# A change to a kernel

A Trainium2 kernel in Tile. Each change is traced through the code before it is run; then its result is given, and at the end why.

## The inputs

From the reference program:

~~~python
D_MODEL = 1024
BATCH = 1
SEQ = 256
DEPTH = 2
DEC_BATCH = 8
DEC_SEQ = 1
PAST_LEN = 256
PAGE_SIZE = 128
HEAD_DIM = 64
D_SB = D_MODEL // 2
D_RWKV = D_MODEL // 2
N_HEADS_SB = D_SB // HEAD_DIM
N_HEADS_RWKV = D_RWKV // HEAD_DIM
RANK_DECAY = D_MODEL // 16
RANK_ICLR = D_MODEL // 16
RANK_GATE = D_MODEL // 8
SB_COLS = 3 * D_SB
RWKV_SPLITS = [D_RWKV, 2 * D_RWKV, 3 * D_RWKV, 3 * D_RWKV + RANK_DECAY, 3 * D_RWKV + RANK_DECAY + RANK_ICLR]
RWKV_COLS = 3 * D_RWKV + RANK_DECAY + RANK_ICLR + RANK_GATE
IN_COLS = SB_COLS + RWKV_COLS
Q_BLOCK = 128
SB_BIAS_LO = -7.0
SB_BIAS_HI = -4.0
S5_GROUP = 16
S5_GROUPS = D_MODEL // S5_GROUP
S5_STATE = 64
D_FF = ((8 * D_MODEL // 3 + 127) // 128) * 128
N_EVEN = (DEPTH + 1) // 2
N_ODD = DEPTH // 2
DN_ALPHA = (2.0 * DEPTH) ** 0.25
DN_BETA = (8.0 * DEPTH) ** -0.25
LN_EPS = 1e-5
GN_EPS = 64e-5
kernel_name = 'hybrid_sb_rwkv7_s5_macaron_deepnorm_step'
_first_inputs = setup_inputs
_narrow_inputs = setup_inputs
~~~

The reference program's inputs, by name, type and shape:

~~~text
x_prompt: float32 [1, 256, 1024]
x_sample: float32 [8, 1, 1024]
cache_k_sb: float32 [1, 20, 128, 8, 64]
cache_v_sb: float32 [1, 20, 128, 8, 64]
page_table: int32 [8, 2]
state_wkv: float32 [1, 8, 8, 64, 64]
state_shift: float32 [1, 8, 1792]
state_s5: float32 [1, 8, 64, 64, 2]
ln_g: float32 [2, 3, 1024]
ln_b: float32 [2, 3, 1024]
ffn1_wg: float32 [2, 1024, 2816]
ffn1_wu: float32 [2, 1024, 2816]
ffn1_wd: float32 [2, 2816, 1024]
ffn2_wg: float32 [2, 1024, 2816]
ffn2_wu: float32 [2, 1024, 2816]
ffn2_wd: float32 [2, 2816, 1024]
w_in_even: float32 [1, 1024, 3328]
w_out_even: float32 [1, 1024, 1024]
sb_bias: float32 [1, 8]
mu_shift: float32 [1, 1792]
w0: float32 [1, 512]
w_w2: float32 [1, 64, 512]
a0: float32 [1, 512]
w_a2: float32 [1, 64, 512]
w_g2: float32 [1, 128, 512]
k_k: float32 [1, 512]
k_a: float32 [1, 512]
r_k: float32 [1, 8, 64]
gn_g: float32 [1, 512]
gn_b: float32 [1, 512]
lam_re: float32 [1, 64, 64]
lam_im: float32 [1, 64, 64]
log_dt: float32 [1, 64]
b_re: float32 [1, 64, 64, 16]
b_im: float32 [1, 64, 64, 16]
c_re: float32 [1, 64, 16, 64]
c_im: float32 [1, 64, 16, 64]
d_skip: float32 [1, 1024]
w_glu_out: float32 [1, 1024, 1024]
w_glu_gate: float32 [1, 1024, 1024]
~~~

## The kernel

This version passes the check below. Parts that the changes do not touch are left out, as marked.

~~~python
import math
from contextlib import ExitStack, contextmanager
import numpy as np
import concourse.bass as bass
import concourse.tile as tile
from concourse import mybir
F32 = mybir.dt.float32
F32R = mybir.dt.float32r
BF16 = mybir.dt.bfloat16
I32 = mybir.dt.int32
AF = mybir.ActivationFunctionType
ALU = mybir.AluOpType
AX = mybir.AxisListType
PSUM = bass.MemoryType.PSUM
DRAM = bass.MemoryType.DRAM
NP = 256
NB = 8
NT = NP + NB
NO = NT + 2
D = 1024
KD = 8
# ... lines 22 to 39 left out
NVEC = 138
# ... lines 41 to 53 left out
NCST = C_CEN + 128
def constants():
    c = np.zeros((128, NCST), np.float32)
    p = np.arange(128)[:, None]
    f = np.arange(128)[None, :]
    c[:, C_ONES:C_ONES + 128] = 1.0 / D
    c[:, C_BONE:C_BONE + 128] = (p // 64 == f // 64)
    t = f % 64
    c[:, C_GRAM:C_GRAM + 128] = np.where(f < 64, t > p % 64, t >= p % 64)
    c[:, C_ID:C_ID + 128] = (p == f)
    c[:, C_TRI:C_TRI + 128] = -1.0 * (p >= f)
    half, b, h = p // 64, (p // 8) % 8, p % 8
    g, m, bb = f // 32, (f % 32) // 8, f % 8
    c[:, C_SEL:C_SEL + 128] = (g % 2 == half) & (b == bb) & (h == 2 * m + g // 2)
    c[:, C_ALL:C_ALL + 128] = -1.0
    for i in range(6):
        w = 2 ** i
        t = np.arange(64)[None, :]
        s = p % 64
        c[:, C_LVL + 64 * i:C_LVL + 64 * i + 64] = ((t // w) % 2 == 1) & (s // w == t // w - 1)
    c[:, C_SCAN:C_SCAN + NT] = 1.0
    c[:, C_SCAN:C_SCAN + NP:64] = 0.0
    c[:, C_SCAN + NP:C_SCAN + NT] = 0.0
    c[:, C_HEAD:C_HEAD + 8] = (p % 32 == np.arange(8)[None, :])
    f = np.arange(64)[None, :]
    c[:, C_DM:C_DM + 64] = (p % 64 == f)
    f = np.arange(128)[None, :]
    c[:, C_CEN:C_CEN + 128] = (p == f) - (p // 64 == f // 64) / 64.0
    return c
# ... lines 83 to 88 stand in the diff
        for k in range(KD):
            for m in range(G1):
                o += [(f + "_wg", layer, k, m), (f + "_wu", layer, k, m)]
    for m in range(G1 if first else 0, KF):
        o += [(f + "_wg", layer, k, m) for k in range(KD)]
# ... lines 94 to 102 left out
GG = 2
def odd_order():
    def glu(k, ms):
        return [(w, 0, k, m) for m in ms for w in ("w_glu_out", "w_glu_gate")]
    o = []
    for k in range(KD - 1):
        o += glu(k, range(GG))
    for k in range(KD - 1):
        o += glu(k, [GG])
    for k in range(KD - 1, KD):
        o += glu(k, range(GG + 1))
    for m in range(GG + 1, KD):
# ... lines 115 to 121 left out
    at, sizes = [0], [2, 4] + [2 * G1] * (KD - 1)
# ... lines 123 to 126 left out
BANKS = dict(A=2, B=3, C=1, D=2)
class Stream:
    def __init__(self, tc, dram, order, raw_p, w_p, ahead):
        self.tc, self.nc, self.dram, self.order = tc, tc.nc, dram, order
        self.raw_p, self.w_p, self.ahead = raw_p, w_p, ahead
        self.at = chunks(len(order))
# ... lines 133 to 137 left out
        self.tiles, self.raws = {}, []
        self.hold = False
        self.after = None
    def load(self, c):
# ... lines 142 to 144 left out
        with ExitStack() as e:
            if self.after:
                e.enter_context(self.tc.issue_after(self.after.ins))
            nc.sync.dma_start(out=raw[:, :w], in_=self.dram[c, :, :w])
        self.raws.append(raw)
    def split(self, c):
# ... lines 151 to 155 left out
        nc.scalar.copy(wh[:, :w], raw[:, :w])
        nc.vector.tensor_tensor(out=wl[:, :w], in0=raw[:, :w], in1=wh[:, :w], op=ALU.subtract)
        self.tiles[c] = (wh, wl)
    def take(self, key):
        assert self.order[self.pos] == key, (self.order[self.pos], key)
# ... lines 161 to 166 left out
        while self.next_split < min(c + 1 + SPLIT * (not self.hold), self.n):
# ... lines 168 to 174 left out
class Trunk:
    def __init__(self, ctx, tc, a, order):
# ... lines 177 to 183 left out
        self.dram = pool("dr", 1, space=DRAM)
        self.psum = pool("ps", 1, space=PSUM)
        self.ws = Stream(tc, a["w"], order, pool("raw", 3), pool("w", 4), 3)
        self.cst = self.const.tile([128, NCST], F32, name="cst")
        self.vec = self.const.tile([128, NVEC], F32, name="vec")
# ... lines 189 to 196 left out
        self.ones = self.cst[:, C_ONES:C_ONES + 128]
        self.ident = self.cst[:, C_ID:C_ID + 128]
    def load(self):
        nc, a = self.nc, self.a
        self.new_x()
        for k0, k1 in ((0, 1), (1, 2), (2, 4), (4, 8)):
            nc.scalar.dma_start(out=self.xn[:, k0:k1, :], in_=a["x"][:, k0:k1, :])
        nc.scalar.dma_start(out=self.vec, in_=a["vec"])
        nc.scalar.dma_start(out=self.cst, in_=a["cst"])
    def split_vec(self):
# ... lines 207 to 209 left out
        nc.vector.tensor_copy(self.gbh, self.vec[:, :96])
        nc.vector.tensor_tensor(out=self.gbl, in0=self.vec[:, :96], in1=self.gbh, op=ALU.subtract)
    def v(self, base, i=0):
        return self.vec[:, base + i:base + i + 1]
    def g(self, ln, k):
        return self.v(V_LN, (ln * KD + k) * 2)
    def b(self, ln, k):
        return self.v(V_LN, (ln * KD + k) * 2 + 1)
    def banks(self, **groups):
        self.groups = {tag: list(g) for tag, g in groups.items()}
    def ps(self, shape, name, tag="mm"):
        g = self.groups[tag].pop(0)
        self.groups[tag].append(g)
        t = self.psum.tile([128, 512], F32, tag=g, name=name, bufs=BANKS[g])
        n = int(np.prod(shape[1:]))
        t = t[:shape[0], :n]
        if len(shape) == 3:
            t = t.rearrange("p (a b) -> p a b", b=shape[2])
        elif len(shape) == 4:
            t = t.rearrange("p (a b c) -> p a b c", b=shape[2], c=shape[3])
        return t
    def block(self, ps, key, xh, xl, start, stop, full=False):
        wh, wl = self.ws.take(key)
        mm = self.nc.tensor.matmul
# ... lines 234 to 236 left out
        mm(ps, lhsT=wh, rhs=xh, start=start, stop=False)
        mm(ps, lhsT=wh, rhs=xl, start=False, stop=False)
# ... lines 239 to 248 left out
    def new_r(self, ln, raw=True, tmp=None, pool=False):
# ... lines 250 to 254 left out
        if raw:
            self.rh = self.xp.tile([128, KD, NO], F32R, tag="rh", name="rh")
            self.rl = self.xp.tile([128, KD, NO], F32R, tag="rl", name="rl")
            s = slice(ln * 16, ln * 16 + 16)
# ... lines 259 to 262 left out
    def put_r(self, ln, m, ps, base=None):
        nc = self.nc
        mm = nc.tensor.matmul
# ... lines 266 to 269 left out
        if m >= H:
            e = self.dk()
            if base is None:
                stt(out=e, in0=self.xn[:, m, :], scalar=ALPHA, in1=self.nmu, op0=ALU.mult, op1=ALU.add)
# ... lines 274 to 276 left out
        elif base is None:
            stt(out=r, in0=self.xn[:, m, :], scalar=ALPHA, in1=ps, op0=ALU.mult, op1=ALU.add)
# ... lines 279 to 282 left out
        if m == H - 1:
# ... lines 284 to 286 left out
            nc.scalar.activation(self.nmu, mu, AF.Copy, scale=-float(KD // H))
            nc.vector.scalar_tensor_tensor(out=self.acc, in0=self.nmu, scalar=float(H), in1=self.acc, op0=ALU.mult, op1=ALU.add)
        for k in () if m < H - 1 else range(H) if m < H else [m]:
# ... lines 290 to 292 left out
            if self.raw:
                last = [nc.scalar.activation(self.rh[:, k, :NT], d, AF.Copy, scale=self.g(ln, k))]
            t = self.sq if k == 0 else self.sp.tile([128, NT], F32, tag="fixt", name="sqk", bufs=3)
            last = [nc.scalar.activation(t, d, AF.Square)]
            if k == KD - 1:
                self.dl, self.var = self.ps([128, NT], "dl", "ms"), self.ps([128, NT], "var", "ms")
                for o, x, y in ((self.dl, self.acc, d), (self.var, self.sq, t)):
# ... lines 300 to 306 left out
            if self.raw:
                self.last_v = stt(out=self.rl[:, k, :NT], in0=d, scalar=self.g(ln, k), in1=self.rh[:, k, :NT],
                                  op0=ALU.mult, op1=ALU.subtract)
        return last
    def table(self, func, after):
        with self.tc.issue_after(after.ins):
            self.nc.scalar.activation(self.eps[:, 2:3], self.eps[:, 0:1], func)
    def stats(self):
# ... lines 315 to 317 left out
        nc.scalar.activation(d2, self.dl, AF.Square)
        self.rstd = self.xp.tile([128, NT], F32, tag="rstd", name="rstd")
        self.last_v = tt(out=self.rstd, in0=self.var, in1=d2, op=ALU.subtract)
        nc.scalar.activation(self.rstd, self.rstd, AF.Sqrt, bias=self.eps[:, 0:1])
        self.nmu = self.xp.tile([128, NT], F32, tag="mu", name="nmu")
        nc.scalar.activation(self.nmu, self.dl, AF.Copy, scale=-1.0)
        self.center(0, 1, nc.vector)
        nc.vector.reciprocal(out=self.rstd, in_=self.rstd)
# ... lines 326 to 332 stand in the diff
        mu = self.sp.tile([128, NT], F32, tag="h", name="mu")
        nc.scalar.copy(mu, self.dl)
        nc.scalar.activation(d2, self.dl, AF.Square)
        v = self.sp.tile([128, NT], F32, tag="fixt", name="v", bufs=3)
        r = lambda k: self.r[:, k, :]
        for k in (7, 6, 5):
            pool(out=r(k), in0=r(k), in1=mu, op=ALU.subtract)
        dve(out=v, in0=self.var, in1=d2, op=ALU.subtract)
        nc.scalar.activation(v, v, AF.Sqrt, bias=self.eps[:, 0:1])
# ... lines 342 to 357 stand in the diff
        e.tensor_tensor(out=d, in0=d, in1=self.nmu[:, None, :].to_broadcast([128, k1 - k0, NT]), op=ALU.add)
    def norm_block(self, ln, k, split=True):
        nc = self.nc
        nc.scalar.activation(self.xn[:, k, :], self.unit(k), AF.Identity, scale=self.g(ln, k), bias=self.b(ln, k))
        if split:
            self.split_block(k)
    def unit(self, k):
        t = self.r[:, k, :]
        self.nc.vector.tensor_tensor(out=t, in0=t, in1=self.rstd, op=ALU.mult)
        return t
    def split_block(self, k):
        nc = self.nc
        nc.scalar.copy(self.xh[:, k, :], self.xn[:, k, :])
        nc.vector.tensor_tensor(out=self.xl[:, k, :], in0=self.xn[:, k, :], in1=self.xh[:, k, :], op=ALU.subtract)
    def new_x(self, split=True):
        self.xn = self.xp.tile([128, KD, NT], F32, tag="xn", name="xn")
# ... lines 374 to 386 left out
    def ffn(self, layer, f, ln_in, ln_out, raw=True):
        nc = self.nc
        with ExitStack() as ctx:
            first = ln_in is None
            self.banks(mm="AABBBC", ms="D", aux="D")
# ... lines 392 to 394 left out
            raw_in = ln_in is not None
            ps = [self.ps([128, NO if raw_in else NT], f"raw{i}") for i in range(2 * G1)]
            xh, xl = (self.rh, self.rl) if raw_in else (self.xh, self.xl)
            for k in range(KD):
                if not raw_in:
                    self.split_block(k)
                for m in range(G1):
                    for i, w in enumerate(("_wg", "_wu")):
                        self.block(ps[2 * m + i], (f + w, layer, k, m), xh[:, k, :], xl[:, k, :], k == 0, k == KD - 1)
            def gate(m, pg, pu):
# ... lines 405 to 407 left out
                nc.vector.scalar_tensor_tensor(out=h, in0=sg, scalar=0.5, in1=pu, op0=ALU.mult, op1=ALU.mult)
                self.last = [nc.scalar.copy(hh[:, m, :], h), self.last_mm]
                self.last_v = nc.vector.tensor_tensor(out=hl[:, m, :], in0=h, in1=hh[:, m, :], op=ALU.subtract)
# ... lines 411 to 417 left out
            else:
                self.new_x()
                done = 0
                for m in range(G1):
# ... lines 422 to 424 left out
                    nc.scalar.activation(sg, tg, AF.Silu, bias=bg)
                    h = self.sp.tile([128, NT], F32, tag="h", name="h")
                    nc.vector.scalar_tensor_tensor(out=h, in0=tu, scalar=bu, in1=sg, op0=ALU.add, op1=ALU.mult)
                    nc.scalar.activation(hh[:, m, :], h, AF.Copy, scale=0.5)
                    nc.vector.scalar_tensor_tensor(out=hl[:, m, :], in0=h, scalar=0.5, in1=hh[:, m, :],
                                                   op0=ALU.mult, op1=ALU.subtract)
                    e = (m + 1) * KD // G1
                    for k in range(done, e):
                        self.norm_block(ln_in, k)
                    done = e
            for m in range(G1, KF):
                pg = self.ps([128, NT], "pg")
                pu = self.ps([128, NT], "pu")
                for ps, w in ((pg, "_wg"), (pu, "_wu")):
                    for k in range(KD):
                        self.block(ps, (f + w, layer, k, m), self.xh[:, k, :], self.xl[:, k, :], k == 0, k == KD - 1)
                last = gate(m, pg, pu)
# ... lines 442 to 444 left out
            self.new_r(ln_out, raw)
            for m in range(KD):
                ps = self.ps([128, NT], "pd")
                for k in range(KF):
                    self.block(ps, (f + "_wd", layer, k, m), hh[:, k, :], hl[:, k, :], k == 0, k == KF - 1)
                self.last = self.put_r(ln_out, m, ps) + [self.last_mm]
                if first:
                    self.advance()
                self.ws.hold = m == KD - 2
# ... lines 454 to 460 stand in the diff
    def even(self, ln_in, ln_out):
        with ExitStack() as ctx:
            self.rw = ctx.enter_context(self.tc.tile_pool(name="rw", bufs=1))
            self._even(ctx, ln_in, ln_out)
    def tw(self, shape, name, bufs=None, tag=None, dt=F32):
# ... lines 466 to 472 left out
    def in_proj(self, mb, ps, raw):
        nc, a = self.nc, self.a
        if raw:
            t, bias = self.fix(ps)
            src, kw = t, dict(bias=bias)
        else:
            src, kw = ps[:, :NT], {}
        if mb < WR:
            which, m = divmod(mb, 4)
            dst = (self.q_t, self.k_t, self.v_t)[which][:, m, :]
            nc.scalar.activation(dst, src, AF.Identity, scale=0.125 if which == 0 else 1.0, **kw)
# ... lines 484 to 487 left out
        nc.scalar.activation(pb[:, 1:], src, AF.Identity, **kw)
        nc.gpsimd.tensor_copy(self.sh_out[:, i, :], pb[:, NP:NP + 1 + NB])
        df = self.tw([128, NT], "df", tag="pb", bufs=4)
        nc.gpsimd.tensor_tensor(out=df[:, :NP], in0=pb[:, 0:NP], in1=pb[:, 1:NP + 1], op=ALU.subtract)
        nc.gpsimd.tensor_tensor(out=df[:, NP:], in0=self.sh_in[:, i, :], in1=pb[:, NP + 1:], op=ALU.subtract)
        if mb == WDA:
            dst = self.wda
        elif mb == WGD:
# ... lines 496 to 499 left out
    def _even(self, ctx, ln_in, ln_out):
        nc, a, cst = self.nc, self.a, self.cst
        mm = nc.tensor.matmul
        raw = ln_in is not None
        bone = cst[:, C_BONE:C_BONE + 128]
        lora = [self.page([128, 512], f"lora{i}") for i in range(2)]
        g2 = self.tw([128, 512], "g2")
        for i in range(2):
            h, o = slice(64 * i, 64 * i + 64), slice(64 - 64 * i, 128 - 64 * i)
# ... lines 509 to 524 left out
        nc.gpsimd.tensor_scalar(out=hv[:, 0:8], in0=self.vec[:, V_W0:V_W0 + 8], scalar1=0.5, scalar2=None, op0=ALU.mult)
        nc.gpsimd.tensor_scalar(out=hv[:, 8:12], in0=self.vec[:, V_KA:V_KA + 4], scalar1=0.5, scalar2=None, op0=ALU.mult)
        nc.gpsimd.tensor_scalar(out=hv[:, 12:16], in0=self.vec[:, V_KA:V_KA + 4], scalar1=-0.5, scalar2=1.0,
# ... lines 528 to 532 left out
        nc.gpsimd.tensor_scalar(out=nmb[:, 0:128], in0=cst[:, C_TRI:C_TRI + 128], scalar1=-NEG, scalar2=None, op0=ALU.mult)
# ... lines 534 to 536 left out
        self.banks(mm="A", rk="B", sa="C", at="D", ms="D")
        ps = [self.ps([128, NO], f"raw{i}", t) for i, t in enumerate(("rk", "rk", "rk", "at", "at", "mm"))]
        for k in range(KD):
            for i, mb in enumerate(FIRST_IN):
                self.block(ps[i], ("w_in_even", 0, k, mb), self.rh[:, k, :], self.rl[:, k, :], k == 0, k == KD - 1)
        self.new_x()
        for i, mb in enumerate(FIRST_IN):
            self.in_proj(mb, ps[i], True)
            if i == 1:
                for k in range(KD):
                    self.norm_block(ln_in, k)
# ... lines 548 to 551 left out
        for mb in NEXT_IN:
            next(prep, None)
            for _ in self.proj(mb):
                pass
        for _ in prep:
# ... lines 557 to 570 left out
        for i, _ in enumerate(self.rwkv_inverse()):
# ... lines 572 to 581 left out
        for _ in tokens:
            pass
        gate = self.rwkv_gate()
        for i, _ in enumerate(self.rwkv_chain(bone)):
# ... lines 586 to 593 left out
        for _ in states:
# ... lines 595 to 598 left out
        for c in range(3):
            self.split_out(self.YT, 4, slice(c * 64, c * 64 + 64))
        self.split_out(self.YT, 4, slice(192, NT))
        for _ in samples:
            next(side, None)
        for _ in side:
            pass
        self.new_r(ln_out, tmp=lambda: self.tmp([128, NT], "dk"), pool=True)
        for m in range(KD):
            self.ws.hold = m == KD - 1
# ... lines 609 to 611 left out
            self.put_r(ln_out, m, ps, self.xn[:, m, :])
        self.stats()
    def other_half(self, bone, sbb, idb, nmb):
# ... lines 615 to 627 left out
        for s in (slice(0, 128), slice(128, NP)):
# ... lines 629 to 632 left out
        self.split_out(self.q_t, 0, slice(NP, NT))
        while self.stage < 4:
            yield
        for m in range(KD):
# ... lines 637 to 641 left out
            nc.vector.scalar_tensor_tensor(out=self.xn[:, m, :], in0=self.xn[:, m, :], scalar=ALPHA, in1=ps,
# ... lines 643 to 650 left out
        ps = self.ps([128, NT], "pi")
# ... lines 652 to 661 left out
    def rwkv_first(self, lora, hv):
        nc = self.nc
        mm = nc.tensor.matmul
# ... lines 665 to 667 left out
        nc.scalar.activation(self.gd, self.gd, AF.Tanh, scale=0.5)
        nc.vector.tensor_scalar(out=self.gd, in0=self.gd, scalar1=0.5, scalar2=0.5, op0=ALU.mult, op1=ALU.add)
        self.lw, self.ti = self.slot([128, 4, NT], "lw"), self.slot([128, 4, NT], "ti")
        for m in range(4):
            pz = self.ps([128, NT], "pz", "rk")
            mm(pz, lhsT=lora[0][:, m * 128:m * 128 + 128], rhs=wa, start=True, stop=True)
            nc.scalar.activation(self.lw[:, m, :], pz, AF.Tanh, scale=0.5, bias=hv[:, m:m + 1])
            pa = self.ps([128, NT], "pa", "rk")
            mm(pa, lhsT=lora[1][:, m * 128:m * 128 + 128], rhs=wa, start=True, stop=True)
            last = nc.scalar.activation(self.ti[:, m, :], pa, AF.Tanh, scale=0.5, bias=hv[:, 4 + m:5 + m])
        with self.tc.issue_after(last.ins):
            self.tables = self.load_exp_ln()
    def rsqrt(self, o, x):
        nc = self.nc
        with self.tc.issue_after(self.tables.ins):
            nc.scalar.activation(o, x, AF.Ln)
            nc.scalar.activation(o, o, AF.Exp, scale=-0.5)
# ... lines 685 to 687 left out
    def rwkv_prep(self, hv, bone):
        nc, cst = self.nc, self.cst
        mm = nc.tensor.matmul
        E1 = self.slot([128, 4, 4, 65], "E1")
        En = self.slot([128, 4, NP], "En")
# ... lines 693 to 696 left out
        self.K = K = self.slot([128, 4, NP], "K")
        self.B = B = self.slot([128, 4, NP], "B")
        self.eC = self.tw([128, 4, 4], "eC")
        scan_mask = cst[:, C_SCAN:C_SCAN + NT]
        c4 = lambda t: t.rearrange("p (c t) -> p c t", t=64)
        yield
        for m in range(4):
            kr, lw, ti = self.kr_t[:, m, :], self.lw[:, m, :], self.ti[:, m, :]
            sq = self.tmp([128, NT], "t0")
            nc.scalar.activation(sq, kr, AF.Square, scale=self.v(V_KK, m))
# ... lines 707 to 716 left out
            with self.tc.issue_after(self.tables.ins):
                nc.scalar.activation(E1[:, m, :, 1:65], c4(cs[:, :NP]), AF.Exp, scale=-CW)
                nc.scalar.copy(self.eC[:, m, :, None], E1[:, m, :, 64:65])
                nc.scalar.activation(sv[:, m, 1, :], cs[:, NP:], AF.Exp, scale=-CW)
                nc.scalar.activation(En[:, m, :], cs[:, :NP], AF.Exp, scale=CW)
# ... lines 722 to 728 left out
            nc.vector.tensor_tensor(out=ar[:, m, :, 0, :], in0=c4(kk[:, :NP]), in1=E1[:, m, :, 0:64], op=ALU.mult)
            nc.vector.tensor_tensor(out=B[:, m, :], in0=kki[:, :NP], in1=En[:, m, :], op=ALU.mult)
            nc.gpsimd.tensor_tensor(out=K[:, m, :], in0=kf[:, :NP], in1=En[:, m, :], op=ALU.mult)
            for i, x in ((2, kf), (4, kk), (5, kki)):
                nc.gpsimd.tensor_copy(sv[:, m, i, :], x[:, NP:])
            yield
        for m in range(4):
            r = self.r_t[:, m, :]
            nc.vector.tensor_tensor(out=ar[:, m, :, 1, :], in0=c4(r[:, :NP]), in1=E1[:, m, :, 1:65], op=ALU.mult)
            nc.gpsimd.tensor_copy(sv[:, m, 0, :], r[:, NP:])
    def rwkv_tokens(self, bone):
# ... lines 740 to 749 left out
        for m in range(4):
            vr = self.vr_t[:, m, :]
            nc.gpsimd.tensor_copy(self.sv[:, m, 3, :], vr[:, NP:])
# ... lines 753 to 790 left out
    def rwkv_inverse(self):
        nc, cst = self.nc, self.cst
        mm = nc.tensor.matmul
# ... lines 794 to 801 left out
        S = [slice(0, 8), slice(8, 16)]
# ... lines 803 to 834 left out
    def rwkv_chain(self, bone):
        nc = self.nc
        mm = nc.tensor.matmul
# ... lines 838 to 840 left out
        S = None
        for c in range(4):
# ... lines 843 to 854 left out
            pu = self.ps([128, 4, 64], "pU", "rk")
# ... lines 856 to 900 left out
        mm = nc.tensor.matmul
# ... lines 902 to 906 left out
        mm(yc, lhsT=self.cst[:, C_CEN:C_CEN + 128], rhs=self.YT[:, :, s], start=True, stop=True)
# ... lines 908 to 918 left out
        nc.scalar.activation(x, pv, AF.Identity, scale=-0.5 / 64, bias=self.eps[:, 3:4])
# ... lines 920 to 930 left out
    def attention(self, sbb, idb, nmb):
        nc, cst = self.nc, self.cst
        mm = nc.tensor.matmul
# ... lines 934 to 986 left out
        nc.scalar.activation(o, o, AF.Exp, scale=-1.0)
        nc.scalar.activation(o, o, AF.Ln, bias=1.0)
        nc.vector.scalar_tensor_tensor(out=o, in0=z, scalar=0.0, in1=o, op0=ALU.max, op1=ALU.add)
    def sample_scores(self, sbb, idx):
        nc, cst, a = self.nc, self.cst, self.a
        mm = nc.tensor.matmul
# ... lines 993 to 1023 left out
    def sample_values(self, idx):
        nc, cst, a = self.nc, self.cst, self.a
        mm = nc.tensor.matmul
        z, sp = self.z_s, self.sp_s
        pc = self.ps([128, NB, 2, 8], "pc", "sa")
        mm(pc, lhsT=cst[:, C_TRI:C_TRI + 128], rhs=sp, start=True, stop=False)
        mm(pc[:, :, 0, :], lhsT=cst[:, C_ALL:C_ALL + 128], rhs=sp[:, :, 1, :], start=False, stop=True)
# ... lines 1031 to 1035 left out
        hd = cst[:, C_HEAD:C_HEAD + 8]
# ... lines 1037 to 1062 left out
        mm(pt, lhsT=oc.rearrange("p g d -> p (g d)"), rhs=self.ident, is_transpose=True, start=True, stop=True)
        for g in range(2):
            for h2 in range(2):
                i = pt[g * 64:g * 64 + 64, :].rearrange("p (b r) -> p r b", b=4)[:, h2:8:2, :]
                nc.vector.tensor_copy(self.q_t[h2 * 64:h2 * 64 + 64, :, NP + 4 * g:NP + 4 * g + 4], i)
    def sample_rwkv(self):
        nc, cst, a = self.nc, self.cst, self.a
        mm = nc.tensor.matmul
# ... lines 1071 to 1075 left out
        nc.scalar.copy(st, pv)
        sd = self.dram.tile([6, NB, 512], F32, tag="sd", name="sd")
# ... lines 1078 to 1093 left out
        S = load(0)
        for h in range(4):
            s = slice(8 * h, 8 * h + 8)
            f = slice(512 * h, 512 * h + 512)
# ... lines 1098 to 1108 left out
            nc.vector.tensor_tensor(out=S, in0=S, in1=t, op=ALU.subtract)
# ... lines 1110 to 1115 left out
        py = self.ps([128, 32], "psy", "rk")
        for g in range(4):
            mm(py[32 * g:32 * g + 32, :], lhsT=ys, rhs=cst[:, C_SEL + 32 * g:C_SEL + 32 * g + 32], start=True, stop=True)
        nc.scalar.copy(self.YT[:, :, NP:NT], py.rearrange("p (m b) -> p m b", b=NB))
    def complex(self, scr):
        nc = self.nc
        Q = 32
        tt = nc.vector.tensor_tensor
        M, A_, S_ = ALU.mult, ALU.add, ALU.subtract
# ... lines 1125 to 1145 left out
    def s5_first(self, scr):
        nc, a, cst = self.nc, self.a, self.cst
        mm = nc.tensor.matmul
        Q, SL, SR = 32, 4, 8
# ... lines 1150 to 1153 left out
        M, A_, S_ = ALU.mult, ALU.add, ALU.subtract
# ... lines 1155 to 1158 left out
        def rint(o, x, scale):
            vs(out=o, in0=x, scalar1=scale, scalar2=None, op0=M)
            vs(out=o, in0=o, scalar1=12582912.0, scalar2=None, op0=A_)
            vs(out=o, in0=o, scalar1=12582912.0, scalar2=None, op0=S_)
        def less(x, n, parts):
            for c in parts:
# ... lines 1165 to 1252 left out
        self.gxd = self.dram.tile([128, Q, 2, 64], F32, name="gxd")
        self.kd = kd = self.dram.tile([Q, 2, 16, 64], F32, name="kd")
# ... lines 1255 to 1258 left out
        for s in range(Q // SL + LAG):
            if s < Q // SL:
                q = slice(s * SL, s * SL + SL)
# ... lines 1262 to 1266 left out
                nc.scalar.copy(gx[:, :, 0, :, 0], cG[:, :, 0])
# ... lines 1268 to 1272 left out
            if s == 10:
                self.wd = wd = self.dram.tile([4, 2, Q, 2, 64], F32, name="wd")
                wt = t_([128, 2, 2, 64], "wt")
                with self.behind():
                    for i in range(2):
# ... lines 1278 to 1280 left out
                        nc.scalar.copy(wt[:, i], ps)
                        for j in range(2):
                            nc.gpsimd.dma_start(out=wd[2 * i + j].rearrange("g q r p -> (q r) g p"), in_=wt[64 * j:64 * j + 64, i])
            if s >= LAG:
                with self.behind():
# ... lines 1286 to 1288 left out
                    nc.scalar.copy(gc, gx[:, :, :, :, 1:5])
# ... lines 1290 to 1301 left out
                    nc.scalar.copy(kt[:, e % 4 * SL // 2:(e % 4 + 1) * SL // 2], pk)
# ... lines 1303 to 1312 left out
        self.as0d = self.dram.tile([128, 2, Q, NB], F32, name="as0d")
        nc.gpsimd.dma_start(out=self.as0d, in_=as0)
        yield
    def s5_second(self, pool, scr):
        nc, a, cst = self.nc, self.a, self.cst
        Q, SL, SR = 32, 4, 8
        self.FT = FT = pool.tile([128, Q, 2, 64], F32, name="FT")
        self.T = T = pool.tile([128, Q, 64], F32, name="T")
# ... lines 1321 to 1326 stand in the diff
        wd, kd = self.wd, self.kd
        co, si, rho4 = self.turn
        us = scr.tile([128, 6, 2, Q], F32, name="us")
        seen = scr.tile([128, 1], F32, name="seen")
        @contextmanager
# ... lines 1332 to 1342 left out
        self.rotd = self.dram.tile([128, Q // 4, 3, 4, 64], F32, name="rotd")
        uv = [(us[:, i, 0], us[:, i, 1]) for i in range(6)]
        nc.vector.tensor_copy(us[:, 0, 0], co)
        nc.vector.tensor_copy(us[:, 0, 1], si)
# ... lines 1347 to 1350 left out
        for s in range(Q // SR):
            q = slice(s * SR, s * SR + SR)
# ... lines 1353 to 1360 left out
            nc.scalar.copy(rot[:, :, 2, :, 1:64], q4(rho4).to_broadcast([128, SR // 4, 4, 63]))
# ... lines 1362 to 1381 left out
        for s in range(Q // SL):
            q = slice(s * SL, s * SL + SL)
# ... lines 1384 to 1397 left out
            tt(out=F1, in0=x, in1=u, op=A_)
            yield
        dU = scr.tile([128, Q], F32, name="dU")
        with now():
            nc.gpsimd.dma_start(out=dU, in_=a["dU"])
# ... lines 1403 to 1408 stand in the diff
            q = slice(s * SL, s * SL + SL)
            u = t_([128, SL, 64], "fu")
            tt(out=u, in0=dm[:, None, :].to_broadcast([128, SL, 64]), in1=dU[:, q, None].to_broadcast([128, SL, 64]), op=M)
            ci = lambda t: t.rearrange("p q (c i) -> p q c i", i=4)
            tt(out=ci(u), in0=ci(u), in1=T[:, q].rearrange("p q (i c) -> p q c i", i=4), op=A_)
            nc.scalar.copy(T[:, q], u)
            if s % 2:
                yield
    def odd(self, ln_in, ln_out):
        nc, a = self.nc, self.a
        mm = nc.tensor.matmul
        Q = 32
        H = [slice(0, 64), slice(64, 128)]
        with ExitStack() as ctx:
            self.banks(mm="BBBC", fb="A", yb="D", ms="D")
# ... lines 1424 to 1426 left out
                rot = p.tile([128, 3, 4, 64], F32, tag="rot", name="rot", bufs=3)
                e.dma_start(out=rot, in_=self.rotd[:, k])
                gx = p.tile([128, 4, 2, 64], F32, tag="gx", name="gx", bufs=3)
                e.dma_start(out=gx, in_=self.gxd[:, 4 * k:4 * k + 4])
                tabs[k] = rot, gx
# ... lines 1432 to 1438 stand in the diff
            fs = p.tile([128, 2, Q, NB], F32, name="fs")
# ... lines 1440 to 1472 stand in the diff
            def tl(name, w=64):
                return p.tile([128, 4, w], F32, tag="tl", name=name, bufs=6)
            def tl2(name):
                return p.tile([128, 2, 4, 64], F32, tag="tl2", name=name, bufs=4)
            def states(k):
                nonlocal pair
                q = slice(4 * k, 4 * k + 4)
                rot, gx = tabs[k]
                f = [self.ps([128, 4, 72], "f", "fb") for r in range(2)]
                for r in range(2):
                    if r:
                        fill()
                    for i in range(4):
                        for h in H:
                            pair = mm(f[r][h, i, :], lhsT=self.FT[h, 4 * k + i, r, :], rhs=U[h, 4 * k + i, 8:80], start=True, stop=True)
# ... lines 1488 to 1495 left out
                for r in range(2):
                    nc.scalar.copy(fs[:, r, q], f[r][:, :, 64:72])
                N = parts[k % 2]
                nc.scalar.copy(N[:, 0:2, :, 0:8], self.s0[:, :, q])
# ... lines 1500 to 1506 left out
                nc.scalar.copy(pcol[:, :, q], N[:, :, :, 72])
                less = p.tile([128, 4, 64], F32, tag="less", name="less", bufs=2)
                nc.scalar.activation(less, gx[:, :, 0, :], AF.Copy, scale=-1.0)
                tabs[k] = N, gx, less
            zs = {}
            def readout(k):
                nonlocal pair, gelu
                N, gx, less = tabs[k]
                py = self.ps([128, 4, 72], "py", "yb")
                for i in range(4):
                    for h in H:
                        mm(py[h, i, :], lhsT=self.T[h, 4 * k + i, :], rhs=U[h, 4 * k + i, 0:72], start=i == 0, stop=False)
# ... lines 1519 to 1530 left out
            def gates(k):
                nonlocal pair
                z = self.ps([128, 4, 72], "z", "yb")
                for j in range(4):
                    for i in range(4):
                        pair = mm(z[32 * i:32 * i + 32, j, :], lhsT=self.sel[:, j, :], rhs=zs[k][:, i, :], start=True, stop=True)
                zh, zl = self.xh[:, k, :], self.xl[:, k, :]
                j4 = lambda t: t[:, :NP].rearrange("p (j c) -> p j c", j=4)
                nc.scalar.copy(j4(zh), z[:, :, 8:72])
                nc.scalar.copy(zh[:, NP:], z[:, 0, 0:8])
                nc.vector.tensor_tensor(out=j4(zl), in0=z[:, :, 8:72], in1=j4(zh), op=ALU.subtract)
                nc.vector.tensor_tensor(out=zl[:, NP:], in0=z[:, 0, 0:8], in1=zh[:, NP:], op=ALU.subtract)
            def gate_blocks(ks, ms):
                for k in ks:
                    for m in ms:
                        for i, w in enumerate(("w_glu_out", "w_glu_gate")):
                            with self.tc.issue_after(pair.ins):
                                self.block(glu[2 * m + i], (w, 0, k, m), self.xh[:, k, :], self.xl[:, k, :], k == 0, k == KD - 1, k == 0 and m < GG)
                            yield
            def run(blocks):
                for _ in blocks:
                    pass
            def fill(n=1):
                nonlocal free
                n = min(n, free) if begun else 0
                for _ in range(n):
                    next(blocks)
                free -= n
            blocks = gate_blocks(range(KD - 1), range(GG))
            free, begun = 0, False
# ... lines 1561 to 1573 stand in the diff
            glu += [self.ps([128, NT], f"glu{i}", "fb") for i in range(2)]
            run(gate_blocks(range(KD - 1), [GG]))
            gates(KD - 1)
            run(gate_blocks([KD - 1], range(GG + 1)))
            tt(s_out, s_out, fs, ALU.add, nc.gpsimd)
            nc.gpsimd.tensor_copy(p_out[:, :, 1], pcol[:, 1])
            tt(p_out[:, :, 0], pcol[:, 0], pcol[:, 3], ALU.subtract, nc.gpsimd)
            nc.sync.dma_start(out=a["s_s5"], in_=s_out)
            nc.sync.dma_start(out=a["p_s5"], in_=p_out)
            self.new_r(ln_out, tmp=lambda: tl("dk", 72).rearrange("p q c -> p (q c)")[:, :NT])
            for m in range(KD):
                if m <= GG:
                    po, pg = glu[2 * m], glu[2 * m + 1]
# ... lines 1587 to 1592 left out
                tanh = nc.scalar.activation(t, pg, AF.Tanh, scale=0.5)
# ... lines 1594 to 1597 left out
                nc.vector.tensor_tensor(out=h[:, :NP].rearrange("p (c j) -> p j c", j=4),
                                        in0=t[:, :NP].rearrange("p (j c) -> p j c", j=4),
                                        in1=po[:, :NP].rearrange("p (j c) -> p j c", j=4), op=ALU.mult)
                nc.vector.tensor_tensor(out=h[:, NP:], in0=t[:, NP:], in1=po[:, NP:], op=ALU.mult)
                self.put_r(ln_out, m, h)
            self.stats()
def trunk(tc, a, order):
    nc = tc.nc
    with ExitStack() as ctx:
        t = Trunk(ctx, tc, a, order)
        t.load()
        with tc.tile_pool(name="s5f", bufs=1) as scr:
# ... lines 1610 to 1612 left out
        with tc.tile_pool(name="s5p", bufs=1) as keep:
            with tc.tile_pool(name="s5s", bufs=1) as scr:
# ... lines 1615 to 1617 left out
                for _ in t.side:
# ... lines 1619 to 1625 left out
def _columns(x):
    return x.T.reshape(x.shape[1] // 128, 128, -1).transpose(1, 0, 2)
def _rows(x):
    return x.transpose(2, 1, 0).reshape(x.shape[2], -1)
def _weights(inp, order):
    at = chunks(len(order))
    o = np.zeros((len(at) - 1, BPC, 128, 128), np.float32)
    c = 0
    v = {}
    for i, (name, layer, k, m) in enumerate(order):
        if name not in v:
            w = inp[name]
            v[name] = w.reshape(w.shape[0], w.shape[1] // 128, 128, w.shape[2] // 128, 128)
        c += i == at[c + 1]
        o[c, i - at[c]] = v[name][layer, k, :, m, :]
    return o.transpose(0, 2, 1, 3).reshape(len(at) - 1, 128, BPC * 128)
def _vectors(inp):
    ln = np.stack([inp["ln_g"].reshape(6, 8, 128), inp["ln_b"].reshape(6, 8, 128)], -1)
    cols = [ln.transpose(2, 0, 1, 3).reshape(128, 96), inp["mu_shift"][0].reshape(14, 128).T]
    for name in ("w0", "a0", "k_k", "k_a", "r_k", "gn_g", "gn_b"):
        cols.append(inp[name][0].reshape(4, 128).T)
    return np.concatenate(cols, 1)
def _s5(inp):
    def pairs(v):
        return np.moveaxis(v.reshape((32, 2, 64) + v.shape[2:]), 0, 2).reshape((128, 32) + v.shape[2:])
    dt = np.broadcast_to(inp["log_dt"][0][:, None], (64, 64))
    b = np.stack([inp["b_re"][0], inp["b_im"][0]], 1).reshape(32, 2, 2, 64, 16)
    c = np.stack([inp["c_re"][0], inp["c_im"][0]], 1).reshape(32, 2, 2, 16, 64)
    d = inp["d_skip"][0].reshape(32, 32).T
    return {
        "lam": np.stack([pairs(inp["lam_re"][0]), pairs(inp["lam_im"][0]), pairs(dt)], 1),
        "bF": np.repeat(b.transpose(1, 4, 0, 2, 3).reshape(32, 32, 2, 64), 4, axis=0),
        "cbG": np.stack([c.transpose(1, 4, 0, 2, 3).reshape(128, 32, 2, 16),
                         b.transpose(1, 3, 0, 2, 4).reshape(128, 32, 2, 16)], 2),
        "dU": np.repeat(d, 4, axis=0),
        "s5_in": inp["state_s5"][0].reshape(8, 32, 2, 64, 2).transpose(2, 3, 4, 1, 0).reshape(128, 2, 32, 8),
    }
def host_inputs(inp, order):
# ... lines 1664 to 1670 stand in the diff
        "cache_k": inp["cache_k_sb"].reshape(-1, 512), "cache_v": inp["cache_v_sb"].reshape(-1, 512),
        "s_wkv_in": state.reshape(128, 2048),
    }
    ins.update(_s5(inp))
    return {k: np.ascontiguousarray(v) for k, v in ins.items()}
def host_outputs(o):
# ... lines 1677 to 1683 left out
    return (y[None, :NP], y[NP:, None], k[None, None, :NP], v[None, None, :NP], pw, sh[None, :1], p5,
            k[None, NP:, None], v[None, NP:, None], sw, sh[None, 1:], s5)
def kernel(**inputs):
    import concourse.bacc as bacc
    from concourse.bass_utils import run_bass_kernel_spmd
    order = weight_order()
    ins = host_inputs({k: np.asarray(v) for k, v in inputs.items()}, order)
# ... lines 1691 to 1695 left out
    with tile.TileContext(nc) as tc:
        trunk(tc, a, order)
    r = run_bass_kernel_spmd(nc, [{"in_" + k: v for k, v in ins.items()}], core_ids=[0])
    o = {k: r.results[0]["out_" + k] for k in _OUTS}
    return tuple(np.ascontiguousarray(v) for v in host_outputs(o))
~~~

## The check

Each version is built for the chip and then run in the instruction-level simulator with its race detector on. The run must end, and the outputs must be finite and agree with the reference within bounds. A version can fail by a data race, a semaphore race, a deadlock, NaN or inf, wrong values, a read of memory that it has not written, or a refusal by the build. The simulator fills memory that was never written with NaN and refuses most reads of bytes that still belong to an earlier tile. Tile gives a tile its slot at its first write; tiles of one tag take their slots in the order in which the code first writes them, while other ready work may be reordered; a deadlock over slots is found when the kernel is built. The race detector takes semaphore waits and drains, with what follows from them, as order. Queue order serves between TensorE's matmuls and transposes, except in the row-tile case below; on another engine it does not order a compute instruction's write after an earlier compute instruction's read, whatever the distance. It also counts as data races, when nothing orders them, two engines on one PSUM bank and 32-partition quadrant, reads included; two matmuls from different row tiles of one tiling mode into one bank and quadrant; and two Pool instructions in which different Q7 cores both read or both write the same 16 partitions, the cores being counted from each operand's start partition. A wait on an engine's compute instruction covers its earlier compute instructions. Most reads of SBUF or PSUM bytes last written under another tensor's name are refused, padding included.

## Change 1, to the kernel above

~~~diff
--- before.py
+++ after.py
@@ -83,6 +83,9 @@
 def select():
     p, i, g = np.arange(128)[:, None, None], np.arange(4)[None, :, None], np.arange(32)[None, None, :]
     return (p == 4 * g + i).astype(np.float32)
+def spread():
+    p, j, m = np.arange(128)[:, None, None], np.arange(4)[None, :, None], np.arange(128)[None, None, :]
+    return (m == 4 * (p % 32) + j).astype(np.float32)
 def gu(layer, f, first):
     o = []
     if first:
@@ -326,7 +329,7 @@
         self.ws.hold = False
         for k0, k1 in ((1, 2), (2, 4), (4, 6), (6, 8)):
             self.center(k0, k1, nc.gpsimd)
-    def finish(self, ln, out):
+    def quick_stats(self):
         nc = self.nc
         dve, pool = nc.vector.tensor_tensor, nc.gpsimd.tensor_tensor
         d2 = self.sp.tile([128, NT], F32, tag="fixt", name="d2", bufs=3)
@@ -342,16 +345,24 @@
         for k in range(2):
             dve(out=r(k), in0=r(k), in1=self.dl, op=ALU.subtract)
         nc.vector.reciprocal(out=self.var, in_=v)
+        self.ws.hold = False
+    def quick_unit(self, k):
+        r, dve = self.r[:, k, :], self.nc.vector.tensor_tensor
+        if 2 <= k < 5:
+            dve(out=r, in0=r, in1=self.dl, op=ALU.subtract)
+        dve(out=r, in0=r, in1=self.var, op=ALU.mult)
+        return r
+    def finish(self, ln, out):
+        nc = self.nc
+        self.quick_stats()
         self.new_x(split=False)
         for k in range(KD):
-            if 2 <= k < 5:
-                dve(out=r(k), in0=r(k), in1=self.dl, op=ALU.subtract)
-            dve(out=r(k), in0=r(k), in1=self.var, op=ALU.mult)
+            r = self.quick_unit(k)
             if k in (4, 7):
-                nc.vector.tensor_scalar(out=self.xn[:, k, :], in0=r(k), scalar1=self.g(ln, k), scalar2=self.b(ln, k),
+                nc.vector.tensor_scalar(out=self.xn[:, k, :], in0=r, scalar1=self.g(ln, k), scalar2=self.b(ln, k),
                                         op0=ALU.mult, op1=ALU.add)
             else:
-                nc.scalar.activation(self.xn[:, k, :], r(k), AF.Identity, scale=self.g(ln, k), bias=self.b(ln, k))
+                nc.scalar.activation(self.xn[:, k, :], r, AF.Identity, scale=self.g(ln, k), bias=self.b(ln, k))
             nc.sync.dma_start(out=out[:, k, :], in_=self.xn[:, k, :])
     def center(self, k0, k1, e):
         d = self.r[:, k0:k1, :]
@@ -454,7 +465,9 @@
                 if first and m == KD - 2:
                     for _ in self.side:
                         pass
-            if ln_out < 5:
+            if ln_out == 3:
+                self.quick_stats()
+            elif ln_out < 5:
                 self.stats()
             else:
                 self.finish(ln_out, self.a["y"])
@@ -1321,6 +1334,7 @@
         self.s0 = pool.tile([128, 2, Q, NB], F32, name="s0")
         self.as0 = pool.tile([128, 2, Q, NB], F32, name="as0")
         self.sel = pool.tile([128, 4, 32], F32, name="sel")
+        self.selu = pool.tile([128, 4, 128], F32, name="selu")
         t_, cmul, cmul_b = self.complex(scr)
         tt = nc.vector.tensor_tensor
         M, A_, S_ = ALU.mult, ALU.add, ALU.subtract
@@ -1403,6 +1417,7 @@
             nc.gpsimd.dma_start(out=self.s0, in_=a["s5_in"])
             nc.gpsimd.dma_start(out=self.as0, in_=self.as0d)
             nc.gpsimd.dma_start(out=self.sel, in_=a["sel"])
+            nc.gpsimd.dma_start(out=self.selu, in_=a["selu"])
         dm = cst[:, C_DM:C_DM + 64]
         yield
         for s in range(Q // SL):
@@ -1432,7 +1447,6 @@
             for k in range(3):
                 tables(k, nc.sync)
             U = p.tile([128, Q, 80], F32, name="U")
-            us = p.tile([128, KD, 4, 80], F32, name="us")
             s_out = self.as0
             p_out = p.tile([128, Q, 2], F32, name="p_out")
             pcol = p.tile([128, 4, Q], F32, name="pcol")
@@ -1440,33 +1454,25 @@
             parts = [p.tile([128, 4, 4, 73], F32, name=f"N{i}") for i in range(2)]
             for t in parts:
                 nc.gpsimd.memset(t[:, :, :, 0:9], 0.0)
-            usd = self.dram.tile([D, 4, 80], F32, name="usd")
             self.new_x(split=False)
-            nc.gpsimd.memset(us[:, :, :, 0:8], 0.0)
-            nc.gpsimd.memset(us[:, :, :, 72:80], 0.0)
             for k in range(KD):
-                t = self.unit(k)
-                kw = dict(scale=self.g(ln_in, k), bias=self.b(ln_in, k))
-                nc.scalar.activation(us[:, k, :, 8:72], t[:, :NP].rearrange("p (c j) -> p j c", j=4), AF.Identity, **kw)
-                nc.scalar.activation(us[:, k, 0, 0:8], t[:, NP:], AF.Identity, **kw)
-                if k == 0:
-                    nc.scalar.activation(us[:, k, 3, 72:80], t[:, NP:], AF.Identity, **kw)
-                else:
-                    nc.gpsimd.tensor_copy(us[:, k, 3, 72:80], us[:, k, 0, 0:8])
-                if k == 0:
+                nc.scalar.activation(self.xn[:, k, :], self.quick_unit(k), AF.Identity, scale=self.g(ln_in, k), bias=self.b(ln_in, k))
+            def rows(k):
+                pu = [self.ps([128, 80], "pu") for _ in range(4)]
+                x = self.xn[:, k, :]
+                xj = x[:, :NP].rearrange("p (c j) -> p j c", j=4)
+                parts = [(slice(8, 72), j, xj[:, j, :]) for j in range(4)]
+                parts += [(slice(0, 8), 0, x[:, NP:]), (slice(72, 80), 3, x[:, NP:])]
+                for n, (o, j, v) in enumerate(parts):
                     for i in range(4):
-                        nc.sync.dma_start(out=U[:, i, :], in_=us[32 * i:32 * i + 32, 0])
-                elif k % 2:
-                    k0 = max(k - 1, 1)
-                    d = usd[k0 * 128:(k + 1) * 128]
-                    nc.sync.dma_start(out=d.rearrange("(k p) j t -> p k (j t)", p=128), in_=us[:, k0:k + 1].rearrange("p k j t -> p k (j t)"))
-                    read = nc.sync.dma_start(out=U[:, 4 * k0:4 * k + 4, :], in_=d.rearrange("(q g) j t -> (g j) q t", g=32))
-                    if k == 1:
-                        self.ws.after = read
-            for k in range(KD):
-                nc.scalar.activation(self.xn[:, k, :], self.r[:, k, :], AF.Identity, scale=self.g(ln_in, k), bias=self.b(ln_in, k))
+                        R = slice(32 * i, 32 * i + 32)
+                        mm(pu[i][:, o], lhsT=self.selu[R, j, :], rhs=v[R], start=n in (0, 4, 5), stop=n >= 3)
+                for i in range(4):
+                    (nc.scalar.copy if i % 2 else nc.vector.tensor_copy)(U[:, 4 * k + i, :], pu[i])
+            for k in range(2):
+                rows(k)
             self.new_h()
-            glu = [self.ps([128, NT], f"glu{i}") for i in range(2 * GG)]
+            glu = []
             pair = gelu = None
             def tt(o, x, y, op, e=nc.vector):
                 e.tensor_tensor(out=o, in0=x, in1=y, op=op)
@@ -1561,13 +1567,17 @@
             for k in range(KD + 1):
                 if k < KD:
                     states(k)
+                if k < 3:
+                    for k2 in range(2 + 2 * k, 4 + 2 * k):
+                        rows(k2)
+                    if k == 2:
+                        glu += [self.ps([128, NT], f"glu{i}") for i in range(2 * GG)]
                 if k > 1:
                     gates(k - 2)
                     free += 2 * GG
                 if k == 3:
                     begun = True
                     fill(4 * GG)
-                    self.ws.after = None
                 if k:
                     readout(k - 1)
             run(blocks)
@@ -1664,7 +1674,7 @@
     x = np.concatenate([inp["x_prompt"][0], inp["x_sample"][:, 0]])
     state = inp["state_wkv"][0].reshape(8, 8, 2, 32, 64).transpose(2, 0, 1, 3, 4)
     ins = {
-        "w": _weights(inp, order), "x": _columns(x), "cst": constants(), "sel": select(), "vec": _vectors(inp),
+        "w": _weights(inp, order), "x": _columns(x), "cst": constants(), "sel": select(), "selu": spread(), "vec": _vectors(inp),
         "lora": np.concatenate([inp["w_w2"][0], inp["w_a2"][0]]), "g2": inp["w_g2"][0],
         "shift": _columns(inp["state_shift"][0]), "sb_bias": np.broadcast_to(inp["sb_bias"][0], (128, 8)),
         "pages": inp["page_table"].reshape(1, 16),
~~~

### Trace

1. The diff, hunk by hunk.
- `spread()`: new host table `selu` [128,4,128], one where `m == 4*(p%32)+j`.
- `finish` is split into `quick_stats`, `quick_unit` and `finish`; they touch `self.r`, PSUM tiles `dl`, `var` (tag "ms"), and `ws.hold`.
- `ffn`: `ln_out == 3` calls `quick_stats` instead of `stats`.
- `s5_second`: new SBUF tile `selu` in the kept pool, 4·128·4 = 2048 B per partition, loaded by a gpsimd DMA.
- `odd`: `us` (8·4·80·4 = 10240 B) and `usd` go, with their memsets, DMAs and `ws.after`. `xn` comes from `quick_unit`. New `rows(k)`: four PSUM tiles `pu` of tag "mm", 24 matmuls, four copies into `U`.
- The `glu` tiles are allocated at `k == 2`; `rows(2..7)` stand inside the loop; `ws.after = None` is removed.
- `host_inputs`: adds "selu".

2. The `finish` split. The same instructions in the same order; `r` is the same slice `self.r[:, k, :]`. `hold = False` comes after the last weight block has been taken. Nothing changes for `ln_out == 5`.

3. `quick_stats` for layer norm 3. Blocks 5, 6, 7 are centred on Pool with `mu`, blocks 0, 1 on DVE with `dl`, blocks 2, 3, 4 in `quick_unit`. Every block is centred once, then multiplied by `self.var`, which `reciprocal(out=self.var, in_=v)` overwrote in fp32. Is `self.nmu` needed afterwards? `put_r` uses it for `m >= H` and rewrites it at `m == H - 1` first; where it is allocated is left out. The tiles `dl` and `var` sit in group D (`D=2`) and stay live until `quick_unit(7)`. In `odd`, the first new D tile is `py` in `readout(0)`, traced later, so it takes a slot released by DVE reads that do not depend on it. No cycle there.

4. Data movement of `rows`. Old layout: `U[(g j), q, t] = us[q*32+g, j, t]`, with sample columns at 0:8 only for j=0 and at 72:80 only for j=3, zero elsewhere. New: `out[m, c] = sum_p selu[p, j, m]·v[p, c]` over `p` in `R`, so row `4g+j` receives `v[32i+g]` and the other rows receive 0. The index mapping equals the old one. Both SBUF operands start at partition 32i, the output at partition 0, which is what the Trainium skill's page "TensorE: Matmul & The Clock Gate" requires of a tile position. The stride-4 fp32 `rhs` is a step within the partition.

5. Bank collisions between row tiles. The four `i` use different row tiles and all 128 output partitions. With `mm="BBBC"`, `pu[0..2]` take tag B (3 slots) and `pu[3]` tag C (1 slot); four live tiles, four banks. In `rows(k+1)` the rotation gives B, B, B, C again. A B slot might pass from row tile 0 to row tile 1, but the new first write follows the release of the old tile, which depends on the copy, and the copy waits on the matmuls by semaphore. Each `pu[i]` is read by one engine only: DVE for i = 0, 2, ScalarE for i = 1, 3. No collision.

6. Slots for `glu`. `rows(0), rows(1)` before the loop; k=0: `rows(2), rows(3)`; k=1: `rows(4), rows(5)`; k=2: `rows(6), rows(7)`, then four `glu` tiles, B, B, B, C. Their first writes come from `fill` once `begun` is set at k=3, after all `pu` are traced. The `pu` copies need only the matmuls and `xn`. `states(k)` reads `U[h, 4k+i, 8:80]`, and `rows(k)` is always traced earlier: k=1 before the loop, k=2 at trip 0, k=7 at trip 2. No deadlock over slots.

7. Space, and the new name. The kept pool grows by 2048 B while `odd` loses 10240 B; during the preceding FFN the growth is 2 KiB and the total cannot be formed. `selu` is written by the DMA in `s5_second` before `odd` reads it. The lines that declare `a[...]` are left out. With `ws.after` never set, `if self.after:` is false, and only a scheduling edge is lost.

8. Flags of the six parts on one bank, tile `pu[i]`. `start=n in (0, 4, 5)`, `stop=n >= 3`.
- n=0: cols 8:72, start. Clears the bank's bits on all four quadrants, writes j=0 rows, sets bits on 8:72.
- n=1, 2, 3: cols 8:72, no start. Bits set, so they add rows 4g+1, 4g+2, 4g+3. n=3 closes the group.
- n=4: cols 0:8, start. Clears the bank's bits again and overwrites 0:8.
- n=5: cols 72:80, start. Same, overwrites 72:80.
The Trainium skill's page "PSUM — Partial Sum Buffer" states that a first matmul clears bits over the bank, not data, and that bytes it does not write keep their values. So if n=4 and n=5 run after n=3, columns 8:72 keep the finished sum, and all 80 columns are written before the copy reads them.

9. Could n=4 run before n=3? Matmuls execute in the order they are issued, so the question is the scheduler's order. n=4 writes disjoint columns and its inputs `xn[:, k, :]` and `selu` are ready at the same moment as those of n=0. If n=4 went between n=0 and n=1, n=1 would overwrite instead of add and rows 4g would be lost. All six parts touch one bank of one tile, whose slot n=0 claims as first write. Tile gives two TensorE accesses to one bank of a tensor queue order, and the heap then follows trace priority. The printed order is therefore kept: n=0..3 precede n=4, 5.

10. Precision and ordering with `xn`. The selection matmul is fp32 with weights 0 and 1, as `gates` does with `self.sel`; each output is one input plus zeros. `xn` is written by ScalarE, read by PE, later by `put_r`; Tile inserts those waits. `rows` has a local `parts`, so the `N` buffers of `odd` are untouched. Neighbouring matmuls of `states` (64-row tiles, group A) and `gates` (group D) use other banks.

11. Weighing. No fault was found that holds on every schedule. The riskiest new access is the restart of the bank at n=4 and n=5 beside the accumulated columns 8:72; it is closed by the loop `for n, (o, j, v) in enumerate(parts)` placing both after the `stop` at n=3. The second risk, four row tiles at once, is closed by `pu = [self.ps([128, 80], "pu") for _ in range(4)]` over "BBBC". What remains is possible only: a build refusal over the extra 2 KiB or a matmul operand, or a reordering of the starts. The version is expected to pass.

Verdict before the run: it passes the check (chance of passing: 66 in 100).

### Result

The version passed the check. It also gave the right result on a Trainium2 chip.

## Why change 1 passed

A near version failed with a data race:

~~~text
PsumBankConflict: PSUM bank conflict (core 0): PE WRITE(pu_11373) and the earlier PE WRITE(pu_11373) both use PSUM bank 4, partitions 0-31, and nothing orders them: the earlier instruction is PE instruction #6674 and engine PE is only synchronized with PE instructions through #6673. PSUM collision: two Tensor Engine matmuls from different row tiles (stationary operands at SBUF partitions 0 and 32, tiling mode 32x128) write the same PSUM bank quadrant (partitions 0-127 and 0-127) without ordering. The PE array runs different row tiles of one tiling mode concurrently; on trn2 this is NRT error 1004 (PSUM_COLLISION) at 4 or more fp32 columns per matmul and silently wrong sums at 1-2 columns.
[cut]
~~~

From that version to this one:

~~~diff
--- before.py
+++ after.py
@@ -1458,15 +1458,20 @@
             for k in range(KD):
                 nc.scalar.activation(self.xn[:, k, :], self.quick_unit(k), AF.Identity, scale=self.g(ln_in, k), bias=self.b(ln_in, k))
-                pu = self.ps([128, 4, 80], "pu")
+            def rows(k):
+                pu = [self.ps([128, 80], "pu") for _ in range(4)]
                 x = self.xn[:, k, :]
                 xj = x[:, :NP].rearrange("p (c j) -> p j c", j=4)
-                for n, (o, j, v) in enumerate([(slice(8, 72), j, xj[:, j, :]) for j in range(4)]
-                                              + [(slice(0, 8), 0, x[:, NP:]), (slice(72, 80), 3, x[:, NP:])]):
+                parts = [(slice(8, 72), j, xj[:, j, :]) for j in range(4)]
+                parts += [(slice(0, 8), 0, x[:, NP:]), (slice(72, 80), 3, x[:, NP:])]
+                for n, (o, j, v) in enumerate(parts):
                     for i in range(4):
                         R = slice(32 * i, 32 * i + 32)
-                        mm(pu[:, i, o], lhsT=self.selu[R, j, :], rhs=v[R], start=n == 0 and i == 0, stop=n >= 3)
-                nc.vector.tensor_copy(U[:, 4 * k:4 * k + 4, :], pu)
+                        mm(pu[i][:, o], lhsT=self.selu[R, j, :], rhs=v[R], start=n in (0, 4, 5), stop=n >= 3)
+                for i in range(4):
+                    (nc.scalar.copy if i % 2 else nc.vector.tensor_copy)(U[:, 4 * k + i, :], pu[i])
+            for k in range(2):
+                rows(k)
             self.new_h()
-            glu = [self.ps([128, NT], f"glu{i}") for i in range(2 * GG)]
+            glu = []
             pair = gelu = None
             def tt(o, x, y, op, e=nc.vector):
@@ -1563,4 +1568,9 @@
                 if k < KD:
                     states(k)
+                if k < 3:
+                    for k2 in range(2 + 2 * k, 4 + 2 * k):
+                        rows(k2)
+                    if k == 2:
+                        glu += [self.ps([128, NT], f"glu{i}") for i in range(2 * GG)]
                 if k > 1:
                     gates(k - 2)
~~~

The change replaces the DRAM round trip of `us` by selection matmuls whose operands `self.selu[R, j, :]` and `v[R]` start at partitions 0, 32, 64 and 96. These are four row tiles, and each writes all 128 output partitions. The rule stands in the message and in the Trainium skill's page "PSUM — Partial Sum Buffer": matmuls from different row tiles of one tiling mode may not write one bank and quadrant without order, and queue order does not give it. The two agree.

The near version held all four outputs in one tile, `pu = self.ps([128, 4, 80], "pu")`: 320 fp32 columns in one bank. Its message names two PE writes to `pu_11373` in bank 4 from stationary partitions 0 and 32, likely `i = 0` and `i = 1` of the first part.

The line `pu = [self.ps([128, 80], "pu") for _ in range(4)]` prevents this. Over `mm="BBBC"` it takes three B slots and the C slot, one bank per row tile. These are the banks of the first four `glu` tiles too; those are allocated at `k == 2`, after `rows(7)`, and first written at `k == 3`, where they take their slots. With `start=n in (0, 4, 5)`, the restarts follow the sum in columns 8:72 and there clear bits only, not data. The chip run gave the right result.

The trace in hindsight. The forecast was right. Step 5 decided it: four live `pu` tiles in four banks, the line that the near version lacked. Step 11 ranked that risk second, behind the restarts at n=4 and n=5. Step 3 is wrong in one detail that decided nothing: `dl` is last read in `quick_unit(4)`, by the branch `if 2 <= k < 5:`, and only `var` stays live until `quick_unit(7)`. Step 3 also passed over the allocation of `self.nmu` that is printed in `stats`, which layer norm 3 no longer runs. Steps 3 and 7 rested on left-out lines: the allocation of the `self.nmu` that `put_r` writes, the declaration of `a["selu"]` and the SBUF total. Step 9 rested on Tile's queue order between TensorE accesses to one bank of a tensor. The result settles that the build accepts the 2048 B of `selu` and the new operands, and that this schedule kept the sums in columns 8:72; other schedules are not run.

To carry over. When a change adds matmuls whose operands are sliced at partitions `32*i` and whose outputs share partitions, check that each row tile of one tiling mode writes its own PSUM tile, unless a wait or an explicit drain orders them, and count that the pool groups hold that many banks beside the tiles already live there.
